# A change to a kernel

A Trainium2 kernel in raw Bass. Each change is traced through the code before it is run; then its result is given, and at the end why.

## The inputs

From the reference program:

~~~python
D_MODEL = 1024
BATCH = 1
SEQ = 128
DEPTH = 2
DEC_BATCH = 1
DEC_SEQ = 256
PAST_LEN = 128
GRID_W = 64
N_A_LAYERS = (DEPTH + 1) // 2
N_C_LAYERS = DEPTH // 2
MIX_W = D_MODEL
A_W = MIX_W // 2
HD_A = 64
H_A = A_W // HD_A
W_LORA = 64
A_LORA = 64
G_LORA = 128
A_COLS = 3 * A_W + 2 * W_LORA + 2 * A_LORA + G_LORA
B_W = MIX_W - A_W
H_B = 4
GD_B = B_W // H_B
CHUNK = 128
AB_COLS = A_COLS + 2 * B_W
CONV_W = 31
CONV_HALF = CONV_W // 2
N_KEYS = 128
N_EXPERTS = N_KEYS * N_KEYS
PEER_HEADS = 8
PEER_TOPK = 16
D_QUERY = 256
D_HALF = D_QUERY // 2
PEER_BLOCK = 128
EPS = 1e-6
LN_EPS = 1e-5
GN_EPS = 64e-5
kernel_name = 'hybrid_rwkv7_gmlp_conformer_peer_dit_step'
~~~

The reference program's inputs, by name, type and shape:

~~~text
x_prompt: float32 [1, 128, 1024]
x_sample: float32 [1, 256, 1024]
state_rwkv: float32 [1, 1, 2, 8, 64, 64]
c: float32 [1, 1024]
c_ctx: float32 [1024]
w_mod: float32 [2, 1024, 6144]
b_mod: float32 [2, 6144]
norm1: float32 [2, 1024]
norm2: float32 [2, 1024]
norm_f: float32 [1024]
w_in_ab: float32 [1, 1024, 2944]
mu_a: float32 [1, 1920]
w0: float32 [1, 2, 512]
w2: float32 [1, 2, 64, 512]
a0: float32 [1, 2, 512]
a2: float32 [1, 2, 64, 512]
g2: float32 [1, 128, 512]
k_k: float32 [1, 512]
k_a: float32 [1, 512]
r_k: float32 [1, 512]
lnx_g: float32 [1, 512]
lnx_b: float32 [1, 512]
lnv_g: float32 [1, 512]
lnv_b: float32 [1, 512]
w_s: float32 [1, 4, 128, 128]
b_s: float32 [1, 4, 128]
w_out_ab: float32 [1, 1024, 1024]
w_pw1: float32 [1, 1024, 2048]
b_pw1: float32 [1, 2048]
conv_k: float32 [1, 31, 1024]
conv_b: float32 [1, 1024]
lnc_g: float32 [1, 1024]
lnc_b: float32 [1, 1024]
w_pw2: float32 [1, 1024, 1024]
b_pw2: float32 [1, 1024]
w_query: float32 [2, 1024, 2048]
sub_keys: float32 [2, 2, 128, 128]
expert_u: float32 [2, 16384, 1024]
expert_v: float32 [2, 16384, 1024]
~~~

## The kernel

This version passes the check below. Parts that the changes do not touch are left out, as marked.

~~~python
from contextlib import ExitStack
import numpy as np
import concourse.bass as bass
from concourse import mybir
P = 128
D = 1024
DC = D // P
T_CTX, T_LAT = 128, 256
T = T_CTX + T_LAT
TB = T // P
GROUPS = ((0, T_CTX), (T_CTX, T))
A_W = 512
# ... lines 13 to 15 left out
IN_CH = 23
CHUNK = 64
NCH = T // CHUNK
TS = T + 1
# ... lines 20 to 24 left out
HEADS, TOPK, NK = 8, 16, 128
# ... lines 26 to 30 left out
SEQ_TILES = 16 + NK * 2
# ... lines 32 to 41 left out
SMALL = [
    ("ident", 128), ("mean_d", 128), ("iota", 128), ("zeros", 128), ("b_mod", 96), ("norm1", 16), ("norm2", 16),
# ... lines 44 to 53 left out
def offsets(entries):
    at, out = 0, {}
    for name, n in entries:
        out[name] = (at, n)
        at += n
# ... lines 59 to 71 stand in the diff
    (N_START + JQ, 2, 0, 1),
    (N_START + 3 * JQ, 3, 1, 2),
# ... lines 74 to 78 left out
class Steps:
    def __init__(self, eng, sem):
        self.eng, self.sem, self.n = eng, sem, 0
    def mark(self, ins):
        self.n += 1
        ins.then_inc(self.sem, 1)
    def settle(self):
        self.eng.wait_ge(self.sem, self.n)
    def link(self, ins):
        self.mark(ins)
        self.settle()
def tcol(c):
    return c * CHUNK + (1 if c * CHUNK >= T_CTX else 0)
SEG = ((0, 0, T_CTX), (T_CTX, LAT0, T_LAT))
SCAN = (
# ... lines 94 to 99 stand in the diff
    if d == 0:
        jobs.append(("VTOK", "A"))
# ... lines 102 to 123 left out
def build_trunk(nc, x_t, small_d, mixer_d, w_tiles, e_u, e_v, y_t, s_new, dbg=None):
    ctx = ExitStack()
    with ctx:
        def sb(name, cols, dt=F32):
            return ctx.enter_context(nc.sbuf_tensor(name, [P, cols], dt))
        def sem(name):
            return ctx.enter_context(nc.semaphore(name))
        x_sb = sb("x_sb", DC * T)
        x3 = x_sb[:, :].rearrange("p (c t) -> p c t", t=T)
        ring = sb("ring", RING * D)
        small = sb("small", NSMALL)
        modv = sb("modv", 192)
# ... lines 136 to 142 stand in the diff
            arena = mixers.enter_context(nc.sbuf_tensor("arena", [P, ARENA], F32))
        h3 = h_sb[:, 0:DC * T].rearrange("p (c t) -> p c t", t=T)
        split = sb("split", SPLIT * 2 * D, F32R)
        h_parts = sb("h_parts", 2 * DC * T, F32R)
# ... lines 147 to 156 left out
        bank = [ctx.enter_context(nc.psum_tensor("bank%d" % i, [P, 512], F32)) for i in range(8)]
        def sm(name, a=0, b=None):
            buf, at = (small, SM) if name in SM else (smallm, MX)
            o, n = at[name]
            return buf[:, o + a:o + (n if b is None else b)]
        def ar(o, n):
            assert o + n <= ARENA, (o, n)
            return arena[:, o:o + n]
        mod4 = modv[:, :].rearrange("p (l c g) -> p l c g", l=2, g=2)
# ... lines 166 to 169 left out
        dense_used = sem("dense_tile_used")
# ... lines 171 to 174 left out
        row_ready = sem("mod_rows_evacuated")
        row_mm = sem("mod_rows_transposed")
# ... lines 177 to 182 left out
        pool_init = sem("pool_init")
        a_step = sem("act_step")
# ... lines 185 to 192 stand in the diff
        xn_ready = sem("x_normed")
# ... lines 194 to 250 left out
        ZS = o
# ... lines 252 to 289 left out
        zc = ar(0, DC * NROW * ROWP).rearrange("p (c r t) -> p c r t", c=DC, t=ROWP)
        CO = DC * NROW * ROWP
        acc = ar(CO, DC * T).rearrange("p (c t) -> p c t", t=T)
        acq = ar(CO + 3072, DC * T).rearrange("p (c t) -> p c t", t=T)
        accs = ar(CO + 6144, DC * T).rearrange("p (c t) -> p c t", t=T)
# ... lines 295 to 321 left out
        both = take(4096)
# ... lines 323 to 335 left out
        fb = take(T).rearrange("p (b h k) -> p b h k", b=3, k=16)
# ... lines 337 to 343 stand in the diff
        @block.sync
        def _(sp):
            def put(n, src, free, count):
                if free is not None:
                    sp.wait_ge(free, count)
                sl = n % RING
                sp.dma_start(ring[:, sl * D:(sl + 1) * D], src).then_inc(w_land[sl], 16)
            def load(n, src):
                m = n - RING
# ... lines 353 to 363 stand in the diff
                base = POS["peer%d" % l]
                E0 = SEQ_TILES * l
                for k, (kind, j) in enumerate(START):
                    load(base + k, w_tiles[wq + j] if kind == "q" else e_u[l, j])
                for first, uq, vq, _ in PHASES:
                    kinds = [(e_u, uq)] * (uq is not None) + [(e_v, vq)] * (vq is not None)
                    steps = 4 // len(kinds)
                    with sp.Fori(0, JQ // steps) as it:
                        for k in range(4):
                            src, q = kinds[k % len(kinds)]
                            j = val(it, steps, q * JQ + k // len(kinds))
# ... lines 375 to 385 stand in the diff
                sp.dma_start(s_new[d].rearrange("q p i -> p q i"), sm("s0", d * 256, (d + 1) * 256)
                             .rearrange("p (q i) -> p q i", i=HEAD)).then_inc(s_out, 16)
            experts(0, T_Q0)
            for n in range(POS["pw1"], POS["peer1"]):
                load(n, w_tiles[n - POS["pw1"] + T_PW1])
            experts(1, T_Q1)
# ... lines 392 to 394 left out
            if dbg is not None:
                sp.dma_start(dbg, arena[:, :]).then_inc(s_out, 16)
# ... lines 397 to 399 left out
        def _(pool):
            pool.memset(zp[:, :, 0:1], 0.0).then_inc(pool_init, 1)
            pool.memset(zp[:, :, T_CTX + 1:T_CTX + 2], 0.0).then_inc(pool_init, 1)
            pool.memset(zp[:, :, TS + 1:TS + 2], 0.0).then_inc(pool_init, 1)
            pool.memset(epsb[:, 0:1], EPS).then_inc(pool_init, 1)
            pool.memset(epsb[:, 1:2], LN_EPS).then_inc(pool_init, 1)
            pool.memset(epsb[:, 2:3], GN_EPS).then_inc(pool_init, 1)
            def rests(l):
                pool.wait_ge(hi_h, l + 1)
                pool.tensor_tensor(hp4[:, 1], ph, hp4[:, 0].bitcast(F32), ALU.subtract).then_inc(lo_h, 1)
                n0, e0 = POS["peer%d" % l], SEQ_TILES * l
                with pool.Fori(0, SEQ_TILES // 4) as it:
                    for k in range(4):
                        r, p_ = (n0 + k) % RING, (e0 + k) % SPLIT
                        pool.wait_ge(hi_ready, val(it, 4, e0 + k + 1))
                        pool.tensor_tensor(split[:, (2 * p_ + 1) * D:(2 * p_ + 2) * D], ring[:, r * D:(r + 1) * D],
                                           split[:, 2 * p_ * D:(2 * p_ + 1) * D].bitcast(F32), ALU.subtract)\
# ... lines 417 to 419 left out
            pool.memset(zc[:, :, :, :], 0.0).then_inc(pool_init, 1)
            rests(1)
        @block.scalar
# ... lines 423 to 428 stand in the diff
                sq3, h3, root = norm_bufs(which)[:3]
                act.activation(sq3, x3, ACT.Square).then_inc(sq_ready, 1)
                act.wait_ge(ss_ready, u + 1)
# ... lines 432 to 437 stand in the diff
                                                 scale=scale5[:, l, which, c, g:g + 1],
                                                 bias=mod4[:, l, 24 * which + c, g:g + 1])
                        ins.then_inc(h_ready, 1)
# ... lines 441 to 460 stand in the diff
                    act.activation(zp[:, m, 1 + LAT0:1 + TS], ps[:, T_CTX:T], ACT.Copy).then_inc(z_evac, 1)
                else:
                    dst = gu[:, m - 15, :] if m < 19 else gv[:, m - 19, :]
                    act.activation(dst, ps[:, 0:T], ACT.Copy).then_inc(z_evac, 1)
# ... lines 465 to 470 left out
            for g in range(4):
                act.wait_ge(gm_t, g + 1)
                act.activation(gtok[:, g * T:(g + 1) * T], bank[g][:, 0:T], ACT.Copy).then_inc(gm_te, 1)
            act.wait_ge(zs_ready, A_CH)
            act.wait_ge(gm_ev, 4)
            act.activation(th, zs[:, 12, :], ACT.Tanh).then_inc(act_ready, 1)
# ... lines 477 to 482 stand in the diff
            for d in range(2):
# ... lines 484 to 495 left out
                act.activation(rt_, tmp3, ACT.Exp, scale=-DECAY).then_inc(ex_ready, 1)
# ... lines 497 to 502 stand in the diff
                    act.wait_ge(rw_mm, j + 1)
# ... lines 504 to 516 left out
                    if name in ("X", "U"):
                        w = 256 * len(SCAN[d][g])
                        act.activation(dst[:, 0:w], ps[:, 0:w], ACT.Copy).then_inc(rw_evA, 1)
                    else:
                        act.activation(dst, ps[:, :], ACT.Copy).then_inc(rw_evA, 1)
            act.wait_ge(st_in, 5)
            act.activation(gq, gy, ACT.Square).then_inc(act_ready, 1)
            for p in range(4):
                act.wait_ge(st_mm, 12 + p + 1)
# ... lines 526 to 531 stand in the diff
                i = 0 if it is None else it
                act.wait_ge(w_land[r], val(i, 16, 16 * (n // RING + 1)))
                act.wait_ge(tile_used, val(i, 4, SEQ_TILES * l + e + 1))
                act.activation(split[:, 2 * p_ * D:(2 * p_ + 1) * D], ring[:, r * D:(r + 1) * D], ACT.Copy)\
                   .then_inc(hi_ready, 1)
            def peer_act(l):
                E0, U0, V0, M0 = SEQ_TILES * l, NK * l, NK * l, NK * l
# ... lines 539 to 541 left out
                act.activation(hp4[:, 0], ph, ACT.Copy).then_inc(hi_h, 1)
                for e in range(SPLIT):
                    round_tile(l, e)
                for e, (kind, j) in enumerate(START):
                    act.wait_ge(tile_used, E0 + e + 1 + SPLIT)
                    if kind == "q":
                        if j >= 2:
                            act.wait_ge(s_mm, 16 * l + j - 1)
                        act.activation(q_sb[:, j % 2, :], bank[j % 2][:, 0:T], ACT.Copy).then_inc(q_evac, 1)
# ... lines 551 to 558 left out
                for k in range(3):
                    act.wait_ge(route_t, 3 * l + k + 1)
                    act.activation(routeT[:, k, :] if k < 2 else gateT[:, 0, :], bank[2 + k][:, 0:T], ACT.Copy)\
                           .then_inc(route_e, 1)
                last_e = SEQ_TILES
                for first, uq, vq, gq_ in PHASES:
                    w = 2 if uq is not None and vq is not None else 1
                    steps = 4 // w
                    def coef_hi(i, s):
                        v = val(i, steps, V0 + vq * JQ + s)
                        sl = s % 2
                        act.activation(cp4[:, sl, 0, :],
                                       buf4[:, vq % 2, bass.ds(val(i, steps, s), 1), :].rearrange("p o t -> p (o t)"),
                                       ACT.Copy).then_inc(chi, 1)
# ... lines 573 to 600 left out
                for b in range(3):
                    for hf in range(2):
                        act.activation(otok[:, b, hf * 512:(hf + 1) * 512], bank[2 * b + hf][:, :], ACT.Copy)\
                           .then_inc(out_evac, 1)
            def scores(l, j):
# ... lines 606 to 608 left out
                act.activation(sc_sb[:, j % 2, :, :], bank[2 + j % 2][:, 0:T].rearrange("p (b k) -> p b k", k=P),
                               ACT.Copy).then_inc(s_evac, 1)
            peer_act(0)
# ... lines 612 to 618 stand in the diff
                               bias=sm("b_pw1", 8 + m, 9 + m)).then_inc(glu_g, 1)
            act.wait_ge(glu_done, 8)
            act.activation(zc[:, :, 0, HALO + ROW:ROWP], zc[:, :, 1, HALO:2 * HALO], ACT.Copy).then_inc(halo_done, 1)
            act.activation(zc[:, :, 1, 0:HALO], zc[:, :, 0, ROW:HALO + ROW], ACT.Copy).then_inc(halo_done, 1)
# ... lines 623 to 625 left out
            act.activation(lroot, bank[5][:, 0:T], ACT.Sqrt, bias=epsb[:, 1:2]).then_inc(st_rt, 1)
            act.wait_ge(st_in, 7)
# ... lines 628 to 641 stand in the diff
        @block.tensor
        def _(pe):
# ... lines 644 to 646 left out
            def wt(n, c):
                o = (n % RING) * D + c * P
                return ring[:, o:o + P]
            def norm_pe(which=0):
                sq3 = norm_bufs(which)[0]
# ... lines 652 to 654 left out
                for c in range(DC):
                    mm = pe.matmul(bank[0][:, 0:T], sm("mean_d"), sq3[:, c, :], start=(c == 0), stop=(c == DC - 1))
                mm.then_inc(ss_ready, 1)
            def linear(n, out, rhs):
                landed(n)
                for c in range(DC):
                    mm = pe.matmul(out, wt(n, c), rhs[c], start=(c == 0), stop=(c == DC - 1))
                mm.then_inc(dense_used, 1)
            hs = [h3[:, c, :] for c in range(DC)]
# ... lines 664 to 667 left out
            def mod_rows(k):
# ... lines 669 to 675 stand in the diff
                        mm = pe.matmul(bank[2 * (k % 2) + hf][0:2, :], sil[:, c, :], ring[:, o:o + 512],
                                       start=(c == 0), stop=(c == DC - 1))
# ... lines 678 to 693 stand in the diff
                if m >= 4:
                    pe.wait_ge(z_evac, m - 3)
                linear(POS["in"] + m, bank[m % 4][:, 0:T], hs)
            pe.wait_ge(z_evac, IN_CH)
# ... lines 698 to 708 left out
            for g in range(4):
                pe.wait_ge(gm_te, g + 1)
                for b in range(3):
                    out = bank[4 + g][:, b * P:(b + 1) * P]
                    pe.matmul(out, gtok[:, g * T + b * P:g * T + (b + 1) * P], sm("w_sT", g * P, (g + 1) * P),
                              start=True, stop=False)
# ... lines 715 to 724 stand in the diff
                q = slice(d * 64, d * 64 + 64)
# ... lines 726 to 730 left out
                for p in range(4):
                    pe.matmul(bank[p][:, 0:TS], sm("w2", p * P, (p + 1) * P)[q], th[q], start=True, stop=True)\
                      .then_inc(lw_mm, 1)
# ... lines 734 to 740 stand in the diff
                        continue
# ... lines 742 to 750 left out
                    if name in ("X", "U", "S", "Y"):
                        s = g
                        for ci, (chain, c) in enumerate(SCAN[d][s]):
                            which = 0 if chain == "lat" else 1
                            g3, w0 = c // 2, (c % 2) * 4
                            for p in range(4):
# ... lines 757 to 759 left out
                                for hp in range(2):
                                    hh = H(hp)
                                    out = ps[hh, col:col + 64]
                                    so = (which * 2 + s % 2) * 256 + p * 64
# ... lines 764 to 843 left out
            for m in range(8):
# ... lines 845 to 850 stand in the diff
                    o = (2 * ((E0 + e) % SPLIT) + x) * D
                    return split[:, o + a:o + b]
                def product(e, out, chunks):
                    for c in chunks:
                        for x, y in ((0, 0), (0, 1), (1, 0)):
                            mm = pe.matmul(out, part(e, x, c * P, (c + 1) * P), hp4[:, y, c, :],
                                           start=(c == 0 and x == 0 and y == 0), stop=(c == DC - 1 and x == 1))
# ... lines 858 to 868 left out
                for e, (kind, j) in enumerate(START):
                    pe.wait_ge(lo_ready, E0 + e + 1)
                    if kind == "q":
                        if j >= 2:
                            pe.wait_ge(q_evac, 16 * l + j - 1)
                        product(e, bank[j % 2][:, 0:T], range(DC)).then_inc(tile_used, 1)
                    else:
                        pe.wait_ge(gelu_done, U0 + j + 1)
                        product(e, bank[6 + j % 2][:, 0:T], range(DC)).then_inc(tile_used, 1)
# ... lines 878 to 884 left out
                for first, uq, vq, gq_ in PHASES:
# ... lines 886 to 903 left out
                    def values(e, sl, half):
                        outs = [(b, hf) for b in range(3) for hf in range(2)]
                        for b, hf in outs[3 * half:3 * half + 3]:
                            for x, y in ((0, 0), (0, 1), (1, 0)):
                                mm = pe.matmul(bank[2 * b + hf][:, :], cp4[:, sl, x, b * P:(b + 1) * P],
                                               part(e, y, hf * 512, (hf + 1) * 512), start=False, stop=True,
                                               skip_group_check=True)
                        return mm
                    def body(i):
                        for s in range(steps):
# ... lines 914 to 916 left out
                            if uq is not None:
# ... lines 918 to 921 left out
                                product(e, bank[ub][:, 0:T], range(4, DC)).then_inc(tile_used, 1)
# ... lines 923 to 941 left out
                for c in range(DC):
# ... lines 943 to 953 left out
            for m in range(8):
                for w in range(2):
                    if m >= 2:
                        pe.wait_ge(glu_done, m - 1)
                    linear(POS["pw1"] + 2 * m + w, bank[2 * (m % 2) + w][:, 0:T], hs)
            pe.wait_ge(conv_tap, 8 * CONV_W)
            for c in range(DC):
                mm = pe.matmul(bank[4][:, 0:T], sm("mean_d"), acc[:, c, :], start=(c == 0), stop=(c == DC - 1))
            mm.then_inc(st_mm, 1)
            pe.wait_ge(act_ready, 9)
# ... lines 964 to 976 stand in the diff
            norm_pe(2)
        @block.vector
        def _(dve):
# ... lines 980 to 982 left out
            def bc(ap, shape):
                return ap.to_broadcast(shape)
            def norm_dve(which=0):
                sq3, h3, root, rstd = norm_bufs(which)
                final = which == 2
# ... lines 988 to 990 left out
                st.link(dve.reciprocal(rstd, root))
                ins = dve.tensor_tensor(sq3, x3, rstd.unsqueeze(1).to_broadcast([P, DC, T]), ALU.mult)
                if not final:
                    ins.then_inc(xn_ready, 1)
                    return
# ... lines 996 to 1013 stand in the diff
            for m in range(A_CH):
# ... lines 1015 to 1017 left out
                st.link(dve.tensor_tensor(t, zp[:, m, 0:TS], zp[:, m, 2:2 + TS], ALU.add))
                st.link(dve.scalar_tensor_tensor(t, t, 0.5, z, ALU.mult, ALU.subtract))
                dve.scalar_tensor_tensor(zs[:, m, :], t, sm("mu", m, m + 1), z, ALU.mult, ALU.add)\
# ... lines 1021 to 1024 left out
            for g in range(4):
                dve.wait_ge(st_rt, g + 1)
                st.link(dve.reciprocal(gs[:, g, :], gs[:, g, :]))
                st.link(dve.tensor_tensor(gc[:, g, :], gc[:, g, :], gs[:, g, :], ALU.mult))
                dve.tensor_scalar(gc[:, g, :], gc[:, g, :], sm("lnv_g", g, g + 1), sm("lnv_b", g, g + 1),
                                  ALU.mult, ALU.add).then_inc(gm_norm, 1)
            for g in range(4):
                dve.wait_ge(gm_mm, g + 1)
                dve.tensor_tensor(yb[:, g, :], gu[:, g, :], bank[4 + g][:, 0:T], ALU.mult).then_inc(gm_ev, 1)
            dve.wait_ge(zs_ready, A_CH)
# ... lines 1035 to 1040 stand in the diff
            dve.scalar_tensor_tensor(nkk, nkk, -1.0, tmp1, ALU.mult, ALU.mult).then_inc(lw_sum, 1)
            dve.memset(ysum[:, :, T_CTX:LAT0], 0.0)
            for d in range(2):
                dve.wait_ge(lw_ev, 8 * d + 8)
                step = 1 if d == 0 else -1
                for p in range(4):
                    ins = dve.tensor_tensor_scan(tmp3[:, p, ::step], sm("keep", d * TS, (d + 1) * TS)[:, ::step],
                                                 tmp1[:, p, ::step], 0.0, ALU.mult, ALU.add)
                ins.then_inc(lw_sum, 1)
# ... lines 1050 to 1053 left out
                for p in range(4):
                    st.mark(dve.tensor_scalar(tmp2[:, p, :], tmp2[:, p, :], -1.0, sm("k_a", p, p + 1),
                                              ALU.add, ALU.mult))
                st.settle()
                st.link(dve.scalar_tensor_tensor(tmp2, tmp2, 1.0, zs[:, 4:8, :], ALU.add, ALU.mult))
                if d == 0:
                    st.link(dve.tensor_copy(kdsum, tmp2))
                else:
                    st.link(dve.tensor_tensor(kdsum, kdsum, tmp2, ALU.add))
# ... lines 1063 to 1070 left out
                st.mark(dve.tensor_tensor(bt_, bt_, kt_, ALU.mult))
                st.settle()
# ... lines 1073 to 1078 stand in the diff
                def band(lev):
                    o = (d * 6 + lev) * 64
                    return sm("bands", o, o + 64).unsqueeze(1).to_broadcast([P, 8, 64])
                for j, (dd, name, g, e) in enumerate(RW_JOBS):
# ... lines 1083 to 1099 left out
                    elif name == "D0":
                        dve.wait_ge(lt_ready, 18 * d + g + 1)
                        st.mark(dve.tensor_tensor(grp(dm), ps3, eye, ALU.add))
                        dve.tensor_tensor(grp(dT), grp(em), eye, ALU.add).then_inc(rw_evV, 1)
                        dve.wait_ge(rw_evV, RW_EV[j][1])
                        dve.tensor_tensor(grp(em), grp(ltm), band(1), ALU.mult).then_inc(lt_ready, 1)
                    elif name[:2] == "GT":
                        lev = LEVELS.index(int(name[2:]))
                        dve.tensor_tensor(grp(dT), grp(dT), ps3, ALU.add).then_inc(rw_evV, 1)
                        if lev + 1 < len(LEVELS):
                            dve.tensor_tensor(grp(em), grp(ltm), band(lev + 2), ALU.mult).then_inc(lt_ready, 1)
                    elif name[0] == "G":
                        dve.tensor_tensor(grp(dm), grp(dm), ps3, ALU.add).then_inc(rw_evV, 1)
                    elif name == "S":
                        s = g
                        n = len(SCAN[d][s])
                        for ci, (chain, c) in enumerate(SCAN[d][s]):
                            which = 0 if chain == "lat" else 1
                            if chain == "ctx" and s == 1:
                                dst = sm("s0", d * 256, d * 256 + 256)
                            else:
                                dst = st4[:, which, (s + 1) % 2, :]
                            ins = dve.tensor_tensor(
                                dst.rearrange("p (q i) -> p q i", i=HEAD),
                                ps[:, ci * 256:(ci + 1) * 256].rearrange("p (q i) -> p q i", i=HEAD),
                                pC3[:, c, :].unsqueeze(2).to_broadcast([P, 4, HEAD]), ALU.mult)
                            if ci < n - 1:
                                st.mark(ins)
                        ins.then_inc(rw_evV, 1)
                    else:
                        s = g
                        n = len(SCAN[d][s])
                        for ci, (chain, c) in enumerate(SCAN[d][s]):
# ... lines 1133 to 1135 left out
                            if d == 0:
                                ins = dve.tensor_copy(y, yp)
                            else:
                                ins = dve.tensor_tensor(y, y, yp, ALU.add)
                            if ci < n - 1:
                                st.mark(ins)
                        ins.then_inc(rw_evV, 1)
            dve.wait_ge(rw_evV, RW_EV[RW_AT[(1, "Y", 3)]][1])
            st.settle()
            st.link(dve.tensor_tensor(tmp0, kdsum, zs[:, 0:4, :], ALU.mult))
            for p in range(4):
                ins = dve.tensor_scalar(tmp0[:, p, :], tmp0[:, p, :], sm("r_k", p, p + 1), None, ALU.mult)
            ins.then_inc(sc_ready, 1)
            for p in range(4):
                dve.wait_ge(st_mm, 8 + p + 1)
                ins = dve.tensor_tensor(gy[:, p, :], ysum[:, p, :], bank[p][:, 0:TS], ALU.subtract)
            ins.then_inc(st_in, 1)
            dve.wait_ge(st_in, 5)
            dve.wait_ge(st_rt, 8)
            st.link(dve.reciprocal(gmean, gmean))
            st.link(dve.tensor_tensor(gy, gy, gmean, ALU.mult))
            for p in range(4):
                st.mark(dve.tensor_scalar(gy[:, p, :], gy[:, p, :], sm("lnx_g", p, p + 1), sm("lnx_b", p, p + 1),
                                          ALU.mult, ALU.add))
# ... lines 1160 to 1163 left out
            st.link(dve.tensor_tensor(gy, gy, rt_, ALU.add))
            for p in range(4):
                dve.wait_ge(kk_ss, 8 + p + 1)
                for t0, c0, n in SEG:
                    ins = dve.tensor_tensor(ya3[:, p * T + t0:p * T + t0 + n], gy[:, p, c0:c0 + n],
                                            bank[4 + p][:, c0:c0 + n], ALU.mult)
            ins.then_inc(mix_ready, 1)
            def residual(l, gate, c, src, done):
                for g, (a, b) in enumerate(GROUPS):
                    ins = dve.scalar_tensor_tensor(x3[:, c, a:b], src[:, a:b], mod4[:, l, gate + c, g:g + 1],
                                                   x3[:, c, a:b], ALU.mult, ALU.add)
                    if done is not None:
# ... lines 1176 to 1186 stand in the diff
                st.settle()
# ... lines 1188 to 1191 left out
                for n, (v, t) in enumerate(zip(vals, tmps)):
                    ins = dve.max(v[:, 8:16], t)
                    if n == 0 and free is not None:
                        ins.then_inc(free, 1)
                        dve.wait_ge(free, free_n[0])
                    else:
                        st.mark(ins)
# ... lines 1199 to 1202 left out
            def peer_dve(l):
# ... lines 1204 to 1212 left out
                for b in range(3):
                    st.link(dve.tensor_tensor(
                        cand.rearrange("p h (a k) -> p h a k", a=16),
                        sv5[:, b, :, 0, :].unsqueeze(3).to_broadcast([P, 8, 16, 16]),
                        sv5[:, b, :, 1, :].unsqueeze(2).to_broadcast([P, 8, 16, 16]), ALU.add))
# ... lines 1218 to 1220 left out
                dve.tensor_tensor(ge, fv, fv[:, :, :, 0:1].to_broadcast([P, 3, 8, 16]), ALU.subtract)\
# ... lines 1222 to 1229 left out
                pos = sm("iota", 0, 16).unsqueeze(1).unsqueeze(1).to_broadcast(shape)
                for b in range(3):
                    for oh, f, c in ((oh1, fa, 0), (oh2, fb, 1)):
                        st.mark(dve.tensor_tensor(oh, pos, f[:, b].unsqueeze(3).to_broadcast(shape), ALU.is_equal))
                    st.settle()
                    for oh, c in ((oh1, 0), (oh2, 1)):
                        st.mark(dve.tensor_tensor(oh, oh, sif5[:, b, :, c, :].unsqueeze(2).to_broadcast(shape),
                                                  ALU.mult))
                    st.settle()
                    for oh, c in ((oh1, 0), (oh2, 1)):
                        dve.tensor_reduce(routes[:, c, b].rearrange("p (h k) -> p h k", k=16), oh, AX, ALU.add)\
# ... lines 1241 to 1245 left out
                dve.tensor_tensor(routes[:, 2].rearrange("p b (h k) -> p b h k", k=16), ge,
                                  gsum.to_broadcast([P, 3, 8, 16]), ALU.mult).then_inc(route, 1)
# ... lines 1248 to 1253 left out
                for first, uq, vq, gq_ in PHASES:
# ... lines 1255 to 1269 left out
                    def gated_cols(i, s):
                        t = bass.ds(val(i, steps * GRP, s * GRP), GRP)
                        dve.wait_ge(col_ready, val(i, steps, M0 + gq_ * JQ + s + 1))
                        dve.tensor_tensor(oh_g, oh_j.unsqueeze(2).to_broadcast([P, GRP, 3, JQ]),
                                          gateT[:, :, t].rearrange("p y t -> p t y").unsqueeze(3)
                                          .to_broadcast([P, GRP, 3, JQ]), ALU.mult).then_inc(oh_ready, 1)
# ... lines 1276 to 1305 left out
                for c in range(DC):
# ... lines 1307 to 1311 left out
            dve.wait_ge(pool_init, 7)
            for m in range(8):
                dve.wait_ge(glu_g, m + 1)
                dve.scalar_tensor_tensor(
                    zc[:, m, :, HALO:HALO + ROW], bank[2 * (m % 2)][:, 0:T].rearrange("p (r t) -> p r t", t=ROW),
                    sm("b_pw1", m, m + 1), glug[:, m % 2, :].rearrange("p (r t) -> p r t", t=ROW),
                    ALU.add, ALU.mult).then_inc(glu_done, 1)
# ... lines 1319 to 1322 left out
            for m in range(8):
                dve.tensor_scalar(row(acc, m), zc[:, m, :, 0:ROW], sm("conv_k", m, m + 1), sm("conv_b", m, m + 1),
                                  ALU.mult, ALU.add).then_inc(conv_tap, 1)
            with dve.Fori(0, CONV_W - 1) as it:
                for m in range(8):
                    dve.wait_ge(conv_tap, it * 8 + (m + 1))
                    k0 = SM["conv_k"][0]
                    dve.scalar_tensor_tensor(row(acc, m), zc[:, m, :, bass.ds(it + 1, ROW)],
                                             small[:, bass.ds(it * 8 + (k0 + 8 + m), 1)], row(acc, m),
                                             ALU.mult, ALU.add).then_inc(conv_tap, 1)
            dve.wait_ge(st_mm, 17)
            dve.tensor_tensor(accs, acc, bank[4][:, 0:T].unsqueeze(1).to_broadcast([P, DC, T]), ALU.subtract)\
               .then_inc(st_in, 1)
            dve.wait_ge(st_in, 6)
# ... lines 1337 to 1347 stand in the diff
def _constants():
    c = {}
    c["ident"] = np.eye(P)
    c["mean_d"] = np.full((P, P), 1.0 / D)
# ... lines 1352 to 1378 left out
def _tiles(w):
    n = w.shape[1] // P
    return w.reshape(DC, P, n, P).transpose(2, 1, 0, 3).reshape(n, P, D)
def kernel(**inputs):
# ... lines 1383 to 1385 left out
    sm = _constants()
    cc = np.concatenate
    sm["b_mod"] = cc([_cols(a["b_mod"][l]) for l in range(2)], 1)
    sm["norm1"] = cc([_cols(a["norm1"][l]) for l in range(2)], 1)
    sm["norm2"] = cc([_cols(a["norm2"][l]) for l in range(2)], 1)
    sm["norm_f"] = _cols(a["norm_f"])
    sm["mu"] = _cols(a["mu_a"][0])
    sm["w0"] = cc([_cols(a["w0"][0, d]) for d in range(2)], 1)
    sm["a0"] = cc([_cols(a["a0"][0, d]) for d in range(2)], 1)
    for k in ("k_k", "k_a", "r_k", "lnx_g", "lnx_b", "lnv_g", "lnv_b", "b_pw1", "conv_b", "lnc_g", "lnc_b", "b_pw2"):
        sm[k] = _cols(a[k][0])
    sm["conv_k"] = cc([_cols(a["conv_k"][0, w]) for w in range(CONV_W)], 1)
# ... lines 1398 to 1406 left out
    cv = cc([a["c_ctx"].reshape(1, D), a["c"].reshape(1, D)], 0)
    sm["cvec"] = cv.reshape(2, DC, P).transpose(2, 1, 0).reshape(P, 16)
    for k, n in SMALL + MIXER:
        assert sm[k].shape == (P, n), (k, sm[k].shape, n)
    small, mixer = (np.ascontiguousarray(cc([sm[k] for k, _ in part], 1)) for part in (SMALL, MIXER))
# ... lines 1412 to 1419 stand in the diff
              "e_v": a["expert_v"].reshape(2, NK, NK, D)}
    nc = _bacc.Bacc("TRN2", target_bir_lowering=False, num_devices=1)
    ap = {k: nc.dram_tensor("in_" + k, v.shape, F32, kind="ExternalInput").ap() for k, v in arrays.items()}
    y_t = nc.dram_tensor("y_t", (D, T), F32, kind="ExternalOutput").ap()
# ... lines 1424 to 1430 left out
~~~

## The check

Each version is built for the chip and then run in the instruction-level simulator with its race detector on. The run must end, and the outputs must be finite and agree with the reference within bounds. A version can fail by a data race, a semaphore race, a deadlock, NaN or inf, wrong values, a read of memory that it has not written, or a refusal by the build. The simulator fills memory that was never written with NaN and refuses most reads of bytes that still belong to an earlier tile. The race detector takes semaphore waits and drains, with what follows from them, as order. Queue order serves between TensorE's matmuls and transposes, except in the row-tile case below; on another engine it does not order a compute instruction's write after an earlier compute instruction's read, whatever the distance. It also counts as data races, when nothing orders them, two engines on one PSUM bank and 32-partition quadrant, reads included; two matmuls from different row tiles of one tiling mode into one bank and quadrant; and two Pool instructions in which different Q7 cores both read or both write the same 16 partitions, the cores being counted from each operand's start partition. A wait on an engine's compute instruction covers its earlier compute instructions. Most reads of SBUF or PSUM bytes last written under another tensor's name are refused, padding included.

## Change 1, to the kernel above

~~~diff
--- before.py
+++ after.py
@@ -59,13 +59,19 @@
     return out, at
 SM, NSMALL = offsets(SMALL)
 MX, NMIXER = offsets(MIXER)
-POS = {"mod": 0, "in": 96, "out": 119, "peer0": 127}
-POS["pw1"] = POS["peer0"] + SEQ_TILES
-POS["pw2"] = POS["pw1"] + 16
-POS["peer1"] = POS["pw2"] + 8
+STREAM = [("mod%d" % _k, DC) for _k in range(6)] + [("in", IN_CH), ("mod6", DC), ("mod7", DC), ("mod8", DC), ("out", 8),
+                                                ("mod9", DC), ("peer0", SEQ_TILES), ("pw1", 16), ("mod10", DC),
+                                                ("pw2", 8), ("mod11", DC), ("peer1", SEQ_TILES)]
+POS, _at = {}, 0
+for _part, _n in STREAM:
+    POS[_part] = _at
+    _at += _n
 N_DENSE0 = POS["peer0"]
+N_DENSE = POS["peer1"] - SEQ_TILES
+T_Q0, T_PW1, T_Q1 = N_DENSE0, N_DENSE0 + 16, N_DENSE + 16
+def dense(n):
+    return n + 1 - (SEQ_TILES if n >= POS["pw1"] else 0)
 START = [("q", j) for j in range(16)] + [("u", j) for j in range(JQ)]
-T_MOD, T_IN, T_OUT, T_Q0, T_PW1, T_PW2, T_Q1 = 0, 96, 119, 127, 143, 159, 167
 N_START = len(START)
 PHASES = (
     (N_START, 1, None, 0),
@@ -94,6 +100,7 @@
     ((("lat", 2), ("ctx", 0)), (("lat", 3), ("ctx", 1)), (("lat", 4),), (("lat", 5),)),
     ((("lat", 5), ("ctx", 1)), (("lat", 4), ("ctx", 0)), (("lat", 3),), (("lat", 2),)),
 )
+MOD_COL = 448
 LEVELS = (2, 4, 8, 16, 32)
 def pair_jobs(d):
     jobs = [("LT", "V"), ("LAK", "V"), ("MRB", "V"), ("MRK", "V")]
@@ -136,7 +143,8 @@
         scale = sb("scale", 2 * 2 * 16)
         silc = sb("silc", 16)
         epsb = sb("epsb", 4)
-        ARENA = 31500
+        MROW = 2 * D
+        ARENA = 44096 - NMIXER - DC * T - 4
         with ExitStack() as mixers:
             h_sb = mixers.enter_context(nc.sbuf_tensor("h_sb", [P, DC * T + 4], F32))
             smallm = mixers.enter_context(nc.sbuf_tensor("smallm", [P, NMIXER], F32))
@@ -185,8 +193,8 @@
         v_step = sem("dve_step")
         g_step = sem("pool_step")
         silc_ready = sem("silc_ready")
-        mod_evac = sem("mod_evacuated")
-        mod_ready = sem("mod_ready")
+        mod_ready = sem("mod_scale_ready")
+        mod_added = sem("mod_bias_added")
         sq_ready = sem("squares_ready")
         ss_ready = sem("mean_square_ready")
         rt_ready = sem("root_ready")
@@ -337,7 +345,7 @@
         ge = take(T).rearrange("p (b h k) -> p b h k", b=3, k=16)
         gsum = take(24).rearrange("p (b h k) -> p b h k", b=3, k=1)
         routes = take(3 * T).rearrange("p (k b x) -> p k b x", k=3, b=3)
-        mrow = arena[0:2, ZS:ZS + 2 * D]
+        mrow = arena[0:2, ARENA - MROW:ARENA]
         def norm_bufs(which):
             return (sq3, h3, root, rstd) if which == 0 else (psq, ph, proot, prstd)
         block = ctx.enter_context(nc.Block())
@@ -353,11 +361,11 @@
                 if m < 0:
                     put(n, src, None, 0)
                 elif m < N_DENSE0:
-                    put(n, src, dense_used, m + 1)
+                    put(n, src, dense_used, dense(m))
                 elif m < POS["pw1"]:
                     put(n, src, lo_ready, m - N_DENSE0 + 1)
                 elif m < POS["peer1"]:
-                    put(n, src, dense_used, N_DENSE0 + m - POS["pw1"] + 1)
+                    put(n, src, dense_used, dense(m))
                 else:
                     put(n, src, lo_ready, SEQ_TILES + m - POS["peer1"] + 1)
             def experts(l, wq):
@@ -375,11 +383,11 @@
                             put(base + first + k, src[l, bass.ds(j, 1), :, :].rearrange("o i d -> (o i) d"),
                                 lo_ready, val(it, 4, E0 + first + k - RING + 1))
             sp.dma_start(small[:, :], small_d).then_inc(s_small, 16)
-            for n in range(4):
+            for n in range(24):
                 load(n, w_tiles[n])
             sp.dma_start(x3, x_t.rearrange("(c p) t -> p c t", p=P)).then_inc(s_x, 16)
             sp.dma_start(smallm[:, :], mixer_d).then_inc(s_mixer, 16)
-            for n in range(4, N_DENSE0):
+            for n in range(24, N_DENSE0):
                 load(n, w_tiles[n])
             sp.wait_ge(rw_evV, RW_EV[RW_AT[(1, "S", 1)]][1])
             for d in range(2):
@@ -423,6 +431,14 @@
         def _(act):
             st = Steps(act, a_step)
             norm_n = [0]
+            def mod_evac(k):
+                act.wait_ge(dense_used, dense(POS["mod%d" % k] + 7))
+                if k >= 2:
+                    act.wait_ge(row_mm, k - 1)
+                for hf in range(2):
+                    ins = act.activation(mrow[:, (k % 2) * D + hf * 512:(k % 2) * D + (hf + 1) * 512],
+                                         bank[2 * (k % 2) + hf][0:2, :], ACT.Copy)
+                ins.then_inc(row_ready, 1)
             def norm_act(l, which):
                 u = norm_n[0]
                 norm_n[0] += 1
@@ -432,6 +448,7 @@
                 act.activation(root, bank[0][:, 0:T], ACT.Sqrt, bias=epsb[:, 0:1]).then_inc(rt_ready, 1)
                 if which < 2:
                     act.wait_ge(xn_ready, u + 1)
+                    act.wait_ge(mod_ready, 2 * l + which + 1)
                     for c in range(DC):
                         for g, (a, b) in enumerate(GROUPS):
                             ins = act.activation(h3[:, c, a:b], sq3[:, c, a:b], ACT.Identity,
@@ -441,20 +458,13 @@
             act.sem_inc(gelu_done, 2)
             act.wait_ge(s_small, 16)
             act.activation(silc[:, :], sm("cvec"), ACT.Silu).then_inc(silc_ready, 1)
+            act.wait_ge(pool_init, 6)
+            for k in range(6):
+                mod_evac(k)
             act.wait_ge(s_x, 16)
-            act.wait_ge(pool_init, 6)
-            for k in range(12):
-                act.wait_ge(dense_used, 8 * k + 8)
-                if k >= 2:
-                    act.wait_ge(row_mm, k - 1)
-                for hf in range(2):
-                    ins = act.activation(mrow[:, (k % 2) * D + hf * 512:(k % 2) * D + (hf + 1) * 512],
-                                         bank[2 * (k % 2) + hf][0:2, :], ACT.Copy)
-                ins.then_inc(row_ready, 1)
-            act.wait_ge(mod_ready, 3)
             norm_act(0, 0)
             for m in range(IN_CH):
-                act.wait_ge(dense_used, POS["in"] + m + 1)
+                act.wait_ge(dense_used, dense(POS["in"] + m))
                 ps = bank[m % 4]
                 if m < A_CH:
                     st.mark(act.activation(zp[:, m, 1:1 + T_CTX], ps[:, 0:T_CTX], ACT.Copy))
@@ -477,6 +487,7 @@
             act.activation(sg, zs[:, 14, :], ACT.Sigmoid).then_inc(act_ready, 1)
             act.wait_ge(kk_sq, 1)
             act.activation(tmp2, nkk, ACT.Square).then_inc(act_ready, 1)
+            mod_evac(6)
             for p in range(4):
                 act.wait_ge(kk_ss, p + 1)
                 act.activation(tmp1[:, p, :], bank[p][:, 0:TS], ACT.Sqrt).then_inc(kk_rt, 1)
@@ -497,6 +508,7 @@
                 act.activation(kt_, tmp3, ACT.Exp, scale=DECAY).then_inc(ex_ready, 1)
                 act.wait_ge(lw_sum, 2 * d + 3)
                 act.activation(at_, tmp1, ACT.Exp, scale=-DECAY).then_inc(ex_ready, 1)
+                mod_evac(7 + d)
                 for j, (dd, name, g, e) in enumerate(RW_JOBS):
                     if dd != d or e != "A":
                         continue
@@ -526,6 +538,7 @@
                 act.activation(gmean[:, p, :], bank[4 + p][:, 0:TS], ACT.Sqrt, bias=epsb[:, 2:3]).then_inc(st_rt, 1)
             act.wait_ge(res_done, 1)
             norm_act(0, 1)
+            mod_evac(9)
             def round_tile(l, e, sem_count=None, it=None):
                 n = POS["peer%d" % l] + e
                 r, p_ = n % RING, (SEQ_TILES * l + e) % SPLIT
@@ -612,7 +625,7 @@
             act.wait_ge(out_used, 16)
             norm_act(1, 0)
             for m in range(8):
-                act.wait_ge(dense_used, N_DENSE0 + 2 * m + 2)
+                act.wait_ge(dense_used, dense(POS["pw1"] + 2 * m + 1))
                 if m >= 2:
                     act.wait_ge(glu_done, m - 1)
                 act.activation(glug[:, m % 2, :], bank[2 * (m % 2) + 1][:, 0:T], ACT.Sigmoid,
@@ -628,14 +641,16 @@
             for c in range(DC):
                 act.activation(h3[:, c, :], accs[:, c, :], ACT.Silu, scale=sm("lnc_g", c, c + 1),
                                bias=sm("lnc_b", c, c + 1)).then_inc(conv_act, 1)
+            mod_evac(10)
             for m in range(8):
-                act.wait_ge(dense_used, N_DENSE0 + 16 + m + 1)
+                act.wait_ge(dense_used, dense(POS["pw2"] + m))
                 if m >= 2:
                     act.wait_ge(res_done, m)
                 act.activation(pw2t[:, m % 2, :], bank[m % 4][:, 0:T], ACT.Identity,
                                bias=sm("b_pw2", m, m + 1)).then_inc(pw2_ev, 1)
             act.wait_ge(res_done, 9)
             norm_act(1, 1)
+            mod_evac(11)
             peer_act(1)
             act.wait_ge(out_used, 32)
             norm_act(0, 2)
@@ -669,7 +684,7 @@
                 if k >= 2:
                     pe.wait_ge(row_ready, k - 1)
                 for c in range(DC):
-                    n = 8 * k + c
+                    n = POS["mod%d" % k] + c
                     landed(n)
                     for hf in range(2):
                         o = (n % RING) * D + hf * 512
@@ -678,16 +693,18 @@
                     mm.then_inc(dense_used, 1)
             def mod_turn(k):
                 pe.wait_ge(row_ready, k + 1)
+                if k >= 1:
+                    pe.wait_ge(mod_added, k)
                 for c in range(8):
-                    o = 2 * (8 * k + c)
+                    o = MOD_COL + 2 * c
                     mm = pe.matmul(bank[7][:, o:o + 2], mrow[:, (k % 2) * D + c * P:(k % 2) * D + (c + 1) * P],
                                    sm("ident", 0, 2)[0:2], start=True, stop=True)
                 mm.then_inc(row_mm, 1)
-            for k in range(12):
+            for k in range(6):
                 mod_rows(k)
                 if k >= 1:
                     mod_turn(k - 1)
-            mod_turn(11)
+            mod_turn(5)
             norm_pe()
             pe.wait_ge(h_ready, 8)
             for m in range(IN_CH):
@@ -715,10 +732,14 @@
                     mm = pe.matmul(out, sm("ones")[0:1], sm("b_s", g * P, (g + 1) * P)[0:1], start=False,
                                    stop=True)
                 mm.then_inc(gm_mm, 1)
+            mod_rows(6)
             pe.wait_ge(act_ready, 7)
             pe.wait_ge(gm_ev, 4)
+            pe.wait_ge(row_ready, 7)
             for p in range(4):
                 pe.matmul(bank[p][:, 0:TS], sm("head_sum"), tmp2[:, p, :], start=True, stop=True).then_inc(kk_ss, 1)
+            mod_turn(6)
+            pe.wait_ge(mod_added, 7)
             def H(hp):
                 return slice(hp * 64, hp * 64 + 64)
             for d in range(2):
@@ -734,7 +755,10 @@
                     pe.matmul(bank[4 + p][:, 0:TS], sm("a2", p * P, (p + 1) * P)[q], zs[q, 13, :], start=True,
                               stop=True).then_inc(lw_mm, 1)
                 pe.wait_ge(lw_ev, 8 * d + 8)
+                mod_rows(7 + d)
+                mod_turn(7 + d)
                 pe.wait_ge(sc_ready, d + 1)
+                pe.wait_ge(mod_added, 8 + d)
                 eye = sm("eye64")
                 for j, (dd, name, g, e) in enumerate(RW_JOBS):
                     if dd != d:
@@ -845,6 +869,9 @@
                 linear(POS["out"] + m, bank[m][:, 0:T], ys)
             pe.wait_ge(res_done, 1)
             norm_pe(1)
+            mod_rows(9)
+            mod_turn(9)
+            pe.wait_ge(mod_added, 10)
             def peer_pe(l):
                 E0, U0, V0, M0 = SEQ_TILES * l, NK * l, NK * l, NK * l
                 def part(e, x, a, b):
@@ -964,13 +991,18 @@
             for c in range(DC):
                 mm = pe.matmul(bank[5][:, 0:T], sm("mean_d"), acq[:, c, :], start=(c == 0), stop=(c == DC - 1))
             mm.then_inc(st_mm, 1)
+            mod_rows(10)
             pe.wait_ge(conv_act, 8)
+            mod_turn(10)
             for m in range(8):
                 if m >= 4:
                     pe.wait_ge(pw2_ev, m - 3)
                 linear(POS["pw2"] + m, bank[m % 4][:, 0:T], hs)
             pe.wait_ge(res_done, 9)
             norm_pe(1)
+            mod_rows(11)
+            mod_turn(11)
+            pe.wait_ge(mod_added, 12)
             pe.wait_ge(h_ready, 32)
             peer_pe(1)
             pe.wait_ge(out_used, 32)
@@ -996,18 +1028,22 @@
                 st.link(ins)
                 dve.tensor_tensor(h3, sq3, sm("norm_f").unsqueeze(2).to_broadcast([P, DC, T]), ALU.mult)\
                    .then_inc(y_ready, 1)
-            dve.wait_ge(row_mm, 12)
-            st.link(dve.tensor_tensor(modv[:, :].rearrange("p (c g) -> p c g", g=2),
-                                      bank[7][:, 0:192].rearrange("p (c g) -> p c g", g=2),
-                                      sm("b_mod").unsqueeze(2).to_broadcast([P, 96, 2]), ALU.add))
-            for l in range(2):
-                for n in range(2):
-                    ins = dve.scalar_tensor_tensor(
+            def mod_add(k):
+                dve.wait_ge(row_mm, k + 1)
+                o = MOD_COL
+                dve.tensor_tensor(modv[:, 16 * k:16 * k + 16].rearrange("p (c g) -> p c g", g=2),
+                                  bank[7][:, o:o + 16].rearrange("p (c g) -> p c g", g=2),
+                                  sm("b_mod", 8 * k, 8 * k + 8).unsqueeze(2).to_broadcast([P, 8, 2]), ALU.add)\
+                   .then_inc(mod_added, 1)
+                dve.wait_ge(mod_added, k + 1)
+                l, n = k // 6, k % 6 // 3
+                if k % 3 == 1:
+                    dve.scalar_tensor_tensor(
                         scale5[:, l, n], mod4[:, l, 24 * n + 8:24 * n + 16], 1.0,
                         sm("norm%d" % (n + 1), 8 * l, 8 * l + 8).unsqueeze(2).to_broadcast([P, 8, 2]),
-                        ALU.add, ALU.mult)
-                    if (l, n) != (0, 0):
-                        ins.then_inc(mod_ready, 1)
+                        ALU.add, ALU.mult).then_inc(mod_ready, 1)
+            for k in range(6):
+                mod_add(k)
             norm_dve()
             dve.wait_ge(pool_init, 3)
             dve.wait_ge(s_mixer, 16)
@@ -1035,6 +1071,7 @@
             for p in range(4):
                 ins = dve.tensor_scalar(nkk[:, p, :], zs[:, 4 + p, :], sm("k_k", p, p + 1), None, ALU.mult)
             ins.then_inc(kk_sq, 1)
+            mod_add(6)
             dve.wait_ge(kk_rt, 4)
             st.link(dve.tensor_scalar(tmp1, tmp1, 1e-12, None, ALU.max))
             st.link(dve.reciprocal(tmp1, tmp1))
@@ -1073,6 +1110,7 @@
                 dve.tensor_tensor(rt_, rt_, zs[:, 0:4, :], ALU.mult)
                 dve.tensor_tensor(kt_, kt_, tmp2, ALU.mult)
                 dve.tensor_tensor(at_, at_, nkk, ALU.mult).then_inc(sc_ready, 1)
+                mod_add(7 + d)
                 strict = sm("strict", 64 * d, 64 * d + 64).unsqueeze(1).to_broadcast([P, 8, 64])
                 incl = sm("incl", 64 * d, 64 * d + 64).unsqueeze(1).to_broadcast([P, 8, 64])
                 eye = sm("eye64").unsqueeze(1).to_broadcast([P, 8, 64])
@@ -1176,11 +1214,12 @@
                         ins.then_inc(done, 1)
                 return ins
             for m in range(8):
-                dve.wait_ge(dense_used, POS["out"] + m + 1)
+                dve.wait_ge(dense_used, dense(POS["out"] + m))
                 ins = residual(0, 16, m, bank[m], None)
             ins.then_inc(res_done, 1)
             dve.wait_ge(res_done, 1)
             norm_dve(1)
+            mod_add(9)
             def top16(rows, vals, idxs, tmps, free=None):
                 for r, v in zip(rows, vals):
                     st.mark(dve.max(v[:, 0:8], r))
@@ -1337,11 +1376,13 @@
             dve.wait_ge(st_rt, 9)
             st.link(dve.reciprocal(lrstd, lroot))
             dve.tensor_tensor(accs, accs, lrstd.unsqueeze(1).to_broadcast([P, DC, T]), ALU.mult).then_inc(st_in, 1)
+            mod_add(10)
             for m in range(8):
                 dve.wait_ge(pw2_ev, m + 1)
                 residual(1, 16, m, pw2t[:, m % 2, :], None).then_inc(res_done, 1)
             dve.wait_ge(res_done, 9)
             norm_dve(1)
+            mod_add(11)
             peer_dve(1)
             dve.wait_ge(out_used, 32)
             norm_dve(2)
@@ -1412,8 +1453,9 @@
     pw1 = _tiles(a["w_pw1"][0])
     pw1 = pw1.reshape(2, 8, P, D).transpose(1, 0, 2, 3).reshape(16, P, D)
     mod = [a["w_mod"][l].reshape(DC, P, 6, D).transpose(2, 0, 1, 3).reshape(48, P, D) for l in range(2)]
-    w = cc(mod + [_tiles(a["w_in_ab"][0]), _tiles(a["w_out_ab"][0]),
-            _tiles(a["w_query"][0]), pw1, _tiles(a["w_pw2"][0]), _tiles(a["w_query"][1])], 0)
+    w = cc([mod[0], _tiles(a["w_in_ab"][0]), mod[1][0:24], _tiles(a["w_out_ab"][0]), mod[1][24:32],
+            _tiles(a["w_query"][0]), pw1, mod[1][32:40], _tiles(a["w_pw2"][0]), mod[1][40:48],
+            _tiles(a["w_query"][1])], 0)
     e_u = np.ascontiguousarray(a["expert_u"].reshape(2, NK, NK, DC, P).transpose(0, 2, 4, 3, 1)).reshape(2, NK, P, D)
     x_t = np.ascontiguousarray(cc([a["x_prompt"][0], a["x_sample"][0]], 0).T)
     arrays = {"x_t": x_t, "small": small, "mixer": mixer, "w_tiles": w, "e_u": e_u,
~~~

### Trace

1. Hunks in order.
 - Constants: `STREAM` builds `POS`; `dense(n)`, `N_DENSE` and the `T_*` tile indices replace literals.
 - `MOD_COL = 448`.
 - `ARENA = 44096 - NMIXER - DC * T - 4`, plus `MROW`.
 - Semaphores: `mod_evac` goes, `mod_added` arrives, `mod_ready` is recounted.
 - `mrow` moves from `ZS` to the last 2048 arena columns.
 - SP: free waits go through `dense(m)`; 24 tiles load before x.
 - ACT: `mod_evac(k)` at twelve places; `mod_ready` wait inside `norm_act`; dense waits recomputed.
 - PE: `mod_rows`/`mod_turn` split over the kernel; bank 7 columns 448:464 are reused.
 - DVE: `mod_add(k)` replaces one large add.
 - Host: `w` is reordered.

2. Positions. mod0..5 take 0..47, in 48..70, mod6 71, mod7 79, mod8 87, out 95, mod9 103, peer0 111, pw1 111+272=383, mod10 399, pw2 407, mod11 415, peer1 423. `N_DENSE0`=111, `N_DENSE`=151, `T_Q0`=111, `T_PW1`=127, `T_Q1`=167. The host array: mod[0] 0..47, in 48..70, mod[1][0:24] 71..94, out 95..102, mod[1][24:32] 103..110, query 111..126, pw1 127..142, mod10 143..150, pw2 151..158, mod11 159..166, query 167. `w_tiles[n - POS["pw1"] + T_PW1]` for n=383..422 gives 127..166. All tiles agree.

3. Do the ring's static slots still hold? The expert loops take four tiles per trip with `r = (n0+k) % RING` and one `w_land` step of 16 per trip, so RING is 4. Old peer0 was 127 and the new one is 111, both 3 mod 4; peer1 is 423 in both. Slot counts use `n // RING + 1`, from the new positions.

4. Is dense order position order on PE? PE runs mod0-5, in, `mod_rows(6)`, `mod_rows(7)`, `mod_rows(8)`, out, `mod_rows(9)`, peer0, pw1, `mod_rows(10)`, pw2, `mod_rows(11)`, peer1: the `STREAM` order. Each consumes one `dense_used` per tile (in `mod_rows` the increment sits at the depth of `for hf`, once per c). `dense(0)`=1, `dense(110)`=111, `dense(383)`=112, `dense(422)`=151. For n=111..114 the free wait is `dense(107..110)`; for n=383, m=379 waits `lo_ready` 269; for n=423, m=419 waits 148. These match.

5. Start-up. SP reaches x only after tile 23, which needs `dense_used` 20, inside mod2. `mod_rows(2)` waits `row_ready` 1; ACT's `mod_evac(0)` needs `pool_init` 6 and `dense_used` 8, and the `s_x` wait now follows the six evacuations. No cycle through x. `mod_turn(k)` waits `mod_added` k; DVE's `mod_add(k-1)` waits `row_mm` k. For k=1: row_mm 1 comes from turn 0, which has no such wait. Last, turn 5 waits added 5. It closes.

6. mrow halves and row banks. `mod_evac(k)` waits `row_mm` k-1, meaning turn k-2 has read that half. `mod_rows(k)` waits `row_ready` k-1, meaning evacuation k-2 has left banks 2*(k%2) and the next. Both hold at k=2, 6 and 11.

7. mod6. Banks 0 and 1 held gtok transposes; PE has already waited `gm_te` 4 in the g loop, so ACT's reads are over. PE then waits `act_ready` 7, `gm_ev` 4 and `row_ready` 7 before the `kk_ss` matmuls reuse banks 0..3. ACT does `Square`, then `mod_evac(6)`, and needs dense(78)=79, which precedes PE's `act_ready` wait. `mod_turn(6)` writes bank 7, last read by DVE's yb product, covered by `gm_ev` 4. DVE sits in `mod_add(6)` for `row_mm` 7; the DVE products needed before that, `kk_sq` among them, are already issued. Then `pe.wait_ge(mod_added, 7)` frees bank 7 for the a2 matmul.

8. mod7 and mod8. PE has `lw_ev` 8d+8, so all eight lora results have left the banks. Rows go to banks 2,3 for d=0 and 0,1 for d=1. Could ACT be stuck before `mod_evac(7+d)`? Its last printed wait is `lw_sum` 2d+3, raised by DVE ahead of `sc_ready`, hence ahead of `mod_add(7+d)`. PE waits `row_ready` 8+d inside `mod_turn`, then `sc_ready`, then `mod_added` 8+d before any job touches bank 7 or the row banks. No engine waits for a later one in a ring. Some ACT and DVE lines in this loop are left out; those printed ahead of `mod_evac(7 + d)` and `mod_add(7 + d)` in a trip show no PE dependence beyond `lw_ev`.

9. mod9. `res_done` 1 means DVE has read banks 0..7. `norm_pe(1)` fills bank 0, which ACT reads; k=9 uses banks 2,3, so no shared bank. Turn 9 is in bank 7; `mod_added` 10 precedes `peer_pe`. ACT reaches `mod_evac(9)` after `norm_act(0,1)`, which needs `xn_ready` (DVE's `norm_dve(1)` precedes `mod_add(9)`) and `mod_ready` 2.

10. mod10 and mod11. Banks 0,1 last held GLU pair m=6, read before `conv_tap` reached 248, which PE awaited. ACT may still read bank 5; this is another bank. Turn 10 waits `row_ready` 11 and so comes after the evacuation, before pw2 writes bank 0. `mod_add(10)` reads bank 7 while pw2 uses banks 0..3. For mod11, `res_done` 9 covers pw2 banks 2,3, and turn 11 waits `mod_added` 11. Final wait 12 equals twelve adds.

11. Values and counts. `mod4` has 48 columns per layer, so 16k is layer k//6, column 8*(k%6). Scale is made at k=1,4,7,10: (0,0),(0,1),(1,0),(1,1), so `mod_ready` is 1..4, matching `2*l + which + 1`. The shift is chunk k-1, an earlier DVE add. Gates: k=2 and 5 precede the first norm, k=8 is in the d=1 loop before `residual(1,16)`, k=11 is before `peer_dve(1)`. `scale5` reads its `modv` after `dve.wait_ge(mod_added, k + 1)`, which covers the unsafe same-engine read that the Trainium skill's Vector engine page warns of. Bank columns end at 464 of 512.

12. PSUM clearing. Every turn matmul has start=True and overwrites alone, so `first_mm` clearing the bank's bits (the Trainium skill's PSUM page) would hurt only a group open in bank 7. None is: each stage waits its readers first, and PE waits before the next bank-7 use.

13. Where does mrow live? All old arena pieces end by 31500 under the old assertion, and their lines are unchanged. The tail starts at 44096-3076-2048-NMIXER = 38972-NMIXER, above 31500 if NMIXER is at most 7472. NMIXER's list is left out, but the visible names (w2 512, w_sT 512, b_s 512, keep 770, bands 768, strict and incl 128 each, head_sum 128 and like items) suggest about 5000. ACT writes each half before PE reads it, under the name arena.

14. Could peer storage overlay the tail? `split` and `h_parts` reuse mixer space after the stack closes. At mod9 ACT goes on to write `h_parts` and `split` without waiting for turn 9's mrow read. These are the first tensors named after the stack closes, far from a tail near column 42000 if placed from the bottom. DVE's peer writes follow `row_mm` 10. Whether psq and ph lie in the tail is in left-out lines; if they are arena slices they lie below 31500. Total space cannot be formed.

15. Forecast. Tile order, counters, banks and gate values all close. The riskiest new access is `mrow` at mod9 to mod11, on memory shared with the peer stage; the offset `ARENA - MROW` closes it against arena users, while the rest depends on unseen layout. A pass is the likelier result, with a data race or space refusal as the remaining risk.

Verdict before the run: it passes the check (chance of passing: 77 in 100).

### Result

The version passed the check.

## Why change 1 passed

A near version failed with a data race:

~~~text
PsumBankConflict: PSUM bank conflict (core 0): PE WRITE(bank7) and the earlier DVE READ(bank7) both use PSUM bank 7, partitions 0-31, and nothing orders them: the earlier instruction is DVE instruction #1 and engine PE is only synchronized with DVE instructions through #0.
Prior Instruction I-12540 : DVE TensorTensor wait:S[mod_rows_transposed]>=1 out=[dt.float32@modv_set:[[192, 128], [1, 16]]] in=[dt.float32@bank7_set+448:[[512, 128], [1, 16]], dt.float32@small_set+512:[[1472, 128], [1, 8], [0, 2]]] op=AluOpType.add  update:S[mod_bias_added]++1
[cut]
~~~

From that version to this one:

~~~diff
--- before.py
+++ after.py
@@ -194,5 +194,4 @@
         g_step = sem("pool_step")
         silc_ready = sem("silc_ready")
-        mod_evac = sem("mod_evacuated")
         mod_ready = sem("mod_scale_ready")
         mod_added = sem("mod_bias_added")
@@ -695,8 +694,8 @@
             def mod_turn(k):
                 pe.wait_ge(row_ready, k + 1)
-                if k >= 2:
-                    pe.wait_ge(mod_added, k - 1)
+                if k >= 1:
+                    pe.wait_ge(mod_added, k)
                 for c in range(8):
-                    o = MOD_COL + 16 * (k % 2) + 2 * c
+                    o = MOD_COL + 2 * c
                     mm = pe.matmul(bank[7][:, o:o + 2], mrow[:, (k % 2) * D + c * P:(k % 2) * D + (c + 1) * P],
                                    sm("ident", 0, 2)[0:2], start=True, stop=True)
@@ -1032,5 +1031,5 @@
             def mod_add(k):
                 dve.wait_ge(row_mm, k + 1)
-                o = MOD_COL + 16 * (k % 2)
+                o = MOD_COL
                 dve.tensor_tensor(modv[:, 16 * k:16 * k + 16].rearrange("p (c g) -> p c g", g=2),
                                   bank[7][:, o:o + 16].rearrange("p (c g) -> p c g", g=2),
~~~

The tightest place is bank 7. `mod_turn(k)` writes `bank[7][:, o:o + 2]` while `mod_add(k-1)` may still be reading that bank. The line that keeps them apart is `pe.wait_ge(mod_added, k)`, under `if k >= 1`. PE issues turn k only after k adds have completed.

The near version alternated column ranges, `MOD_COL + 16 * (k % 2)`, and waited `mod_added` k-1 only from `k >= 2`. Turn 1 therefore had no wait on add 0. The message names I-12540, which waits `mod_rows_transposed` >= 1 and reads bank 7 at +448: that is `mod_add(0)`. The PE write is cut off, but only `mod_turn(1)`, in columns 464 to 479, fits: turn 0 comes before add 0, and turn 2 waits `mod_added` 1. Disjoint columns gave no protection.

The deciding rule is in the message and on the Trainium skill's PSUM page: a TensorE write and a VectorE read may not meet in one bank and 32-partition quadrant, whatever the columns. With every pair now ordered, one 16-column range suffices, so `o = MOD_COL` is safe. The `gtok` matmuls into bank 7 follow add 5 through `xn_ready` and `h_ready`; later users are held by `mod_added` waits 7, 8 + d, 10 and 12, and turn 11 by its own wait for 11.

On a chip. No chip run of this version is shown, and a pass in the simulator leaves that open.

The trace in hindsight. The forecast was right. Steps 5, 10 and 12 carry it. Step 5 uses the `mod_added` wait only against deadlock; step 12's "PE waits before the next bank-7 use" covers the race only in general, and no step sets turn 1 against add 0.

Step 1 is false: "`mod_evac(k)` at twelve places". There are six printed call sites (the loop over 6, then 6, 7 + d, 9, 10, 11), making twelve calls.

Step 13's "about 5000" is a guess, and its claim about old arena pieces rests on left-out `take` lines. Step 14 also rests on left-out layout, and step 8 partly on left-out loop lines. The pass settles space, and the mrow overlay in this simulator run.

To carry over. When a PSUM bank is reused in turns by TensorE and VectorE, check that every write, the second turn included, waits for the previous read to complete; separate columns of one bank and quadrant do not replace that wait.
